# Moving the first output-projection weight half, the value tiles, the transposed-row buffers and one probability buffer inside the shared SBUF arena, and loading expert 1 earlier

A Trainium2 kernel in raw Bass, reviewed for correctness before it was run.

## The reference

~~~python
import math
import jax
import jax.numpy as jnp
from jax import lax
import numpy as np
D_MODEL = 1024
BATCH = 1
SEQ = 128
DEPTH = 2
DEC_BATCH = 1
DEC_SEQ = 512
PAST_LEN = 128
GRID_W = 64
POOL_WINDOWS = (2, 4, 8, 16)
POOL_GROUP = 128
POOL_WIDTH = POOL_GROUP * len(POOL_WINDOWS)
N_HEADS = 8
QK_NOPE = 64
QK_ROPE = 32
QK_HEAD = QK_NOPE + QK_ROPE
V_HEAD = 64
Q_RANK = 384
KV_RANK = 256
ATTN_WIDTH = N_HEADS * V_HEAD
MIX_WIDTH = POOL_WIDTH + ATTN_WIDTH
IN_WIDTH = POOL_WIDTH + Q_RANK + KV_RANK + QK_ROPE
N_EXPERTS = 16
N_GROUPS = 4
EXPERTS_PER_GROUP = N_EXPERTS // N_GROUPS
TOP_K = 2
D_EXPERT = 256
ROPE_BASE = 10000.0
EPS = 1e-6
Q_BLOCK = 128
kernel_name = 'hybrid_pool_mla_moe_diffusion_step'
def rms_norm(x, g):
    xf = x.astype(jnp.float32)
    y = xf * lax.rsqrt(jnp.mean(xf * xf, axis=-1, keepdims=True) + EPS)
    return (y * g.astype(jnp.float32)).astype(x.dtype)
def axial_rope(rows):
    row = jnp.repeat(jnp.arange(rows), GRID_W).astype(jnp.float32)
    col = jnp.tile(jnp.arange(GRID_W), rows).astype(jnp.float32)
    n_freq = QK_ROPE // 4
    inv = ROPE_BASE ** (-jnp.arange(n_freq, dtype=jnp.float32) / n_freq)
    ang = jnp.concatenate([row[:, None] * inv, col[:, None] * inv], axis=-1)
    return jnp.cos(ang)[:, None, :], jnp.sin(ang)[:, None, :]
def apply_rope(t, cos, sin):
    half = QK_ROPE // 2
    nope = t[..., :QK_NOPE]
    r1 = t[..., QK_NOPE:QK_NOPE + half].astype(jnp.float32)
    r2 = t[..., QK_NOPE + half:].astype(jnp.float32)
    rot = jnp.concatenate([r1 * cos - r2 * sin, r1 * sin + r2 * cos], axis=-1).astype(t.dtype)
    return jnp.concatenate([nope, rot], axis=-1)
def pool_mixer(u, pool_w, pool_scale):
    B, L, _ = u.shape
    uf = u.astype(jnp.float32)
    csum = jnp.concatenate([jnp.zeros((B, 1, POOL_WIDTH), jnp.float32), jnp.cumsum(uf, axis=1)], axis=1)
    t = jnp.arange(L)
    outs = []
    for g, w in enumerate(POOL_WINDOWS):
        lo = jnp.clip(t - w // 2, 0, L)
        hi = jnp.clip(t + w // 2, 0, L)
        sl = slice(g * POOL_GROUP, (g + 1) * POOL_GROUP)
        cg = csum[:, :, sl]
        mean = (cg[:, hi] - cg[:, lo]) / (hi - lo).astype(jnp.float32)[None, :, None]
        d = (mean - uf[:, :, sl]).astype(u.dtype)
        outs.append(d @ pool_w[g])
    return jnp.concatenate(outs, axis=-1) * pool_scale
def mla_keys(ckv, kr, w_ukv, k_norm_g):
    B, N, _ = ckv.shape
    kv = (ckv @ w_ukv).reshape(B, N, N_HEADS, QK_NOPE + V_HEAD)
    k_nope, v = kv[..., :QK_NOPE], kv[..., QK_NOPE:]
    k = jnp.concatenate([k_nope, jnp.broadcast_to(kr[:, :, None, :], (B, N, N_HEADS, QK_ROPE))], axis=-1)
    return rms_norm(k, k_norm_g), v
def attend(q, k, v):
    B, L, H, Dk = q.shape
    nb = L // Q_BLOCK
    qb = jnp.moveaxis(q.reshape(B, nb, Q_BLOCK, H, Dk), 1, 0)
    scale = 1.0 / math.sqrt(Dk)
    def block(qi):
        s = jnp.einsum('bqhd,bkhd->bhqk', qi, k, preferred_element_type=jnp.float32) * scale
        p = jax.nn.softmax(s, axis=-1).astype(v.dtype)
        return jnp.einsum('bhqk,bkhd->bqhd', p, v)
    o = lax.map(block, qb)
    return jnp.moveaxis(o, 0, 1).reshape(B, L, H * v.shape[-1])
def moe(h, router_w, router_b, w_gate, w_up, w_down):
    B, L, D = h.shape
    t = h.reshape(B * L, D)
    scores = jax.nn.sigmoid(jnp.dot(t, router_w, preferred_element_type=jnp.float32))
    sel = scores + router_b.astype(jnp.float32)
    grp_score = jnp.sum(lax.top_k(sel.reshape(-1, N_GROUPS, EXPERTS_PER_GROUP), TOP_K)[0], axis=-1)
    best = jnp.argmax(grp_score, axis=-1)
    in_group = (jnp.arange(N_EXPERTS) // EXPERTS_PER_GROUP)[None, :] == best[:, None]
    _, idx = lax.top_k(jnp.where(in_group, sel, -jnp.inf), TOP_K)
    wts = jnp.take_along_axis(scores, idx, axis=-1)
    wts = wts / jnp.sum(wts, axis=-1, keepdims=True)
    gates = jnp.sum(jax.nn.one_hot(idx, N_EXPERTS, dtype=jnp.float32) * wts[..., None], axis=1).astype(h.dtype)
    a = jnp.einsum('td,edf->tef', t, w_gate)
    b = jnp.einsum('td,edf->tef', t, w_up)
    act = jax.nn.silu(a) * b * gates[:, :, None]
    return jnp.einsum('tef,efd->td', act, w_down).reshape(B, L, D)
def trunk_layer(x, cond, p, router_w, router_b, latent_ctx):
    B, L, _ = x.shape
    mod = (jax.nn.silu(cond) @ p['ada_w'] + p['ada_b'])[:, None, :]
    shift1, scale1, gate1, shift2, scale2, gate2 = jnp.split(mod, 6, axis=-1)
    h = rms_norm(x, p['norm1_g']) * (1 + scale1) + shift1
    proj = h @ p['w_in']
    u, cq, ckv, kr = jnp.split(proj, [POOL_WIDTH, POOL_WIDTH + Q_RANK, POOL_WIDTH + Q_RANK + KV_RANK], axis=-1)
    pool_out = pool_mixer(u, p['pool_w'], p['pool_scale'])
    ckv = rms_norm(ckv, p['kv_a_norm_g'])
    q = (rms_norm(cq, p['q_a_norm_g']) @ p['w_uq']).reshape(B, L, N_HEADS, QK_HEAD)
    q = rms_norm(q, p['q_norm_g'])
    k, v = mla_keys(ckv, kr, p['w_ukv'], p['k_norm_g'])
    if latent_ctx is not None:
        k_ctx, v_ctx, cos, sin = latent_ctx
        q = apply_rope(q, cos, sin)
        k = jnp.concatenate([k_ctx, apply_rope(k, cos, sin)], axis=1)
        v = jnp.concatenate([v_ctx, v], axis=1)
    attn = attend(q, k, v)
    x = x + gate1 * (jnp.concatenate([pool_out, attn], axis=-1) @ p['w_out'])
    h2 = rms_norm(x, p['norm2_g']) * (1 + scale2) + shift2
    x = x + gate2 * moe(h2, router_w, router_b, p['w_gate'], p['w_up'], p['w_down'])
    return x, ckv, kr
def setup_inputs(seed: int = 0) -> dict:
    key = jax.random.key(seed)
    ks = jax.random.split(key, 32)
    def nrm(k, shape, s):
        return jax.random.normal(k, shape, jnp.float32) * s
    def gain(k, shape):
        return 1.0 + 0.05 * jax.random.normal(k, shape, jnp.float32)
    return {
        'x_prompt': nrm(ks[0], (BATCH, SEQ, D_MODEL), 1.0),
        'x_sample': nrm(ks[1], (DEC_BATCH, DEC_SEQ, D_MODEL), 1.0),
        'cache_ckv': nrm(ks[2], (DEC_BATCH, DEPTH, PAST_LEN, KV_RANK), 1.0),
        'cache_krope': nrm(ks[3], (DEC_BATCH, DEPTH, PAST_LEN, QK_ROPE), 1.0),
        'c': nrm(ks[4], (DEC_BATCH, D_MODEL), 1.0),
        'c_ctx': nrm(ks[5], (D_MODEL,), 1.0),
        'ada_w': nrm(ks[6], (DEPTH, D_MODEL, 6 * D_MODEL), 0.5 * D_MODEL ** -0.5),
        'ada_b': nrm(ks[7], (DEPTH, 6 * D_MODEL), 0.02),
        'norm1_g': gain(ks[8], (DEPTH, D_MODEL)),
        'norm2_g': gain(ks[9], (DEPTH, D_MODEL)),
        'w_in': nrm(ks[10], (DEPTH, D_MODEL, IN_WIDTH), D_MODEL ** -0.5),
        'pool_w': nrm(ks[11], (DEPTH, len(POOL_WINDOWS), POOL_GROUP, POOL_GROUP), POOL_GROUP ** -0.5),
        'pool_scale': gain(ks[12], (DEPTH, POOL_WIDTH)),
        'q_a_norm_g': gain(ks[13], (DEPTH, Q_RANK)),
        'w_uq': nrm(ks[14], (DEPTH, Q_RANK, N_HEADS * QK_HEAD), Q_RANK ** -0.5),
        'kv_a_norm_g': gain(ks[15], (DEPTH, KV_RANK)),
        'w_ukv': nrm(ks[16], (DEPTH, KV_RANK, N_HEADS * (QK_NOPE + V_HEAD)), KV_RANK ** -0.5),
        'q_norm_g': gain(ks[17], (DEPTH, QK_HEAD)),
        'k_norm_g': gain(ks[18], (DEPTH, QK_HEAD)),
        'w_out': nrm(ks[19], (DEPTH, MIX_WIDTH, D_MODEL), MIX_WIDTH ** -0.5),
        'router_w': nrm(ks[20], (D_MODEL, N_EXPERTS), D_MODEL ** -0.5),
        'router_b': nrm(ks[21], (N_EXPERTS,), 0.01),
        'w_gate': nrm(ks[22], (DEPTH, N_EXPERTS, D_MODEL, D_EXPERT), D_MODEL ** -0.5),
        'w_up': nrm(ks[23], (DEPTH, N_EXPERTS, D_MODEL, D_EXPERT), D_MODEL ** -0.5),
        'w_down': nrm(ks[24], (DEPTH, N_EXPERTS, D_EXPERT, D_MODEL), D_EXPERT ** -0.5),
    }
def reference(x_prompt, x_sample, cache_ckv, cache_krope, c, c_ctx, ada_w, ada_b, norm1_g, norm2_g, w_in, pool_w,
              pool_scale, q_a_norm_g, w_uq, kv_a_norm_g, w_ukv, q_norm_g, k_norm_g, w_out, router_w, router_b,
              w_gate, w_up, w_down):
    rows = x_sample.shape[1] // GRID_W
    cos, sin = axial_rope(rows)
    y_prompt, y_sample = x_prompt, x_sample
    ckv_list, kr_list = [], []
    for l in range(DEPTH):
        p = dict(ada_w=ada_w[l], ada_b=ada_b[l], norm1_g=norm1_g[l], norm2_g=norm2_g[l], w_in=w_in[l],
                 pool_w=pool_w[l], pool_scale=pool_scale[l], q_a_norm_g=q_a_norm_g[l], w_uq=w_uq[l],
                 kv_a_norm_g=kv_a_norm_g[l], w_ukv=w_ukv[l], q_norm_g=q_norm_g[l], k_norm_g=k_norm_g[l],
                 w_out=w_out[l], w_gate=w_gate[l], w_up=w_up[l], w_down=w_down[l])
        y_prompt, ckv, kr = trunk_layer(y_prompt, c_ctx[None, :], p, router_w, router_b, None)
        ckv_list.append(ckv)
        kr_list.append(kr)
        k_ctx, v_ctx = mla_keys(cache_ckv[:, l], cache_krope[:, l], w_ukv[l], k_norm_g[l])
        y_sample, _, _ = trunk_layer(y_sample, c, p, router_w, router_b, (k_ctx, v_ctx, cos, sin))
    new_ckv = jnp.stack(ckv_list, axis=1)
    new_krope = jnp.stack(kr_list, axis=1)
    return (y_prompt, y_sample, new_ckv, new_krope)
_drawn_inputs = setup_inputs
def setup_inputs(seed=0):
    import zlib
    import numpy as np
    out = dict(_drawn_inputs(seed))
    spreads = {}
    factors = {'cache_ckv': 2.916,
     'cache_krope': 5.507,
     'q_a_norm_g': 6.488,
     'q_norm_g': 8.0,
     'k_norm_g': 8.0}
    for name, (base, spread) in spreads.items():
        noise = np.random.default_rng([zlib.crc32(name.encode()), seed]).standard_normal(out[name].shape)
        drawn = base * np.exp(spread * noise) if base else spread * noise
        out[name] = jnp.asarray(drawn.astype(out[name].dtype))
    for name, factor in factors.items():
        out[name] = (out[name] * factor).astype(out[name].dtype)
    return out
~~~

## The kernel before

This version passed the check below.

Parts that the change does not touch are left out, as marked.

~~~python
from contextlib import ExitStack
import numpy as np
import concourse.bass as bass
from concourse import mybir
F32 = mybir.dt.float32
F16 = mybir.dt.float16
I32 = mybir.dt.int32
U32 = mybir.dt.uint32
ALU = mybir.AluOpType
ACT = mybir.ActivationFunctionType
AX = mybir.AxisListType
P = 128
DEPTH = 2
D = 1024
DC = D // P
SEQ, DEC = 128, 512
NT = (SEQ + DEC) // P
NTOK = NT * P
GRID_W = 64
WINDOWS = (2, 4, 8, 16)
NG = len(WINDOWS)
POOLW = NG * P
H = 8
NOPE, ROPE, VH = 64, 32, 64
QH = NOPE + ROPE
QR, KVR = 384, 256
QC, KC = QR // P, KVR // P
INW = POOLW + QR + KVR + ROPE
NE, EG, GE = 16, 4, 4
DE = 256
EPS = 1e-6
ROOT = D ** -0.5
SCALE = 1.0 / float(np.sqrt(QH))
NKT = NT + 1
NLK = NKT - 1
CTX = NKT - 1
NPIECE = 6
HALF = 512
CH = 32
NSTEP = 19
TILES = [(c_ * CH, CH) for c_ in range(P // CH)]
QUEUE = [0, 1, 1, 2]
FIRST_CHUNKS = P // CH
NSTEP_MIN = 2 * NTOK // P
NCHUNK = FIRST_CHUNKS * NSTEP
NQ = 3
NSLOT = NSTEP * P
RING = 5
PIECE = D
NPIECES = 6
USED_0 = 4
EARLY = [[0, 1], list(range(NT))]
DIAG = [(), (3, 4)]
NGRP = H
UNITS = [(1 + 2 * (g_ % 2) + i_, 2 * (g_ // 2) + hh_, g_) for g_ in range(NGRP) for i_ in range(2) for hh_ in range(2)]
NU = len(UNITS)
LAST_OF = {UNITS[n][2]: n for n in range(NU)}
PV_AT = {LAST_OF[g_] + 4: g_ for g_ in range(NGRP)}
GAP = 16
PW = GAP + SEQ + GAP + DEC + GAP
CTX0, LAT0 = GAP, GAP + SEQ + GAP
STEPS = NT + NG
TURNS = []
# ... lines 64 to 71 left out
TURN_AT = [{name: i for i, name in enumerate(order)} for order in TURNS]
NTURN = len(TURNS[0])
GROUPS = [(0, 0), (0, 1), (0, 2), (1, 0), (1, 1), (1, 2)]
LAYER_GROUPS = [[1, 2, 3], [4, 5]]
ADA_PACE = (1.1, 1.3)
ADA_AT = [{int(s_ * pace): divmod(s_, DC + 2) for s_ in range(len(gs_) * (DC + 2))}
          for gs_, pace in zip(LAYER_GROUPS, ADA_PACE)]
def constants():
# ... lines 80 to 98 left out
    col = np.tile(np.arange(GRID_W), rows).astype(np.float32)
# ... lines 100 to 109 left out
    put("edge", np.tile(edge.reshape(1, -1), (P, 1)))
# ... lines 111 to 115 left out
    half("upto", i[:, None] <= i[None, :])
    half("ones16", np.ones((P, P)))
    half("row", np.tile(i[None, :] + 1, (P, 1)))
    half("step", np.tile(np.arange(NSTEP)[None], (P, 1)))
    half("token", np.arange(NT)[None] * P + i[:, None])
    put("ones", np.ones((P, P), np.float32))
    put("lower", np.tile((i[:4, None] > i[None, :4]).astype(np.float32).reshape(1, -1), (P, 1)))
    half("chunk", np.tile(np.arange(NCHUNK)[None], (P, 1)))
    least = np.tile((np.arange(NTOK // CH) * CH).astype(np.float32), (NE, 1))
    least[:, 0] = -1
    least[1::2, 1] = -1
    least[0, 0:FIRST_CHUNKS] = -1
    half("least", np.tile(least.reshape(1, -1), (P, 1)))
    put("mhalf", np.full((P, 8), -0.5, np.float32))
    return np.concatenate(cols, 1), at
def step_kernel(nc, x_prompt, x_sample, cache_ckv, cache_krope, c, c_ctx, ada_w, ada_b, norm1_g, norm2_g, w_in, pool_w,
                pool_scale, q_a_norm_g, w_uq, kv_a_norm_g, w_ukv, q_norm_g, k_norm_g, w_out, router_w, router_b,
                w_gate, w_up, w_down, consts, y_prompt, y_sample, new_ckv, new_krope, const_at):
    es = ExitStack()
    with es:
        def sb(name, shape, dt=F32):
            return es.enter_context(nc.sbuf_tensor(name, shape, dt))
        def sem(name):
            return es.enter_context(nc.semaphore(name))
        x = sb("x", [P, NT, D])
        actT = sb("actT", [P, DC, NTOK])
        big = sb("big", [P, 39552])
        cst = sb("cst", [P, sum(n for _, n in const_at.values())])
        part_s = sb("part_s", [P, HALF])
        bias_s = sb("bias_s", [P, HALF])
        condT = sb("condT", [P, DC, 32])
        gcol = sb("gcol", [P, DC, 2])
        scol = sb("scol", [P, DC, 2])
        gn1 = sb("gn1", [P, DC])
        g2col = sb("g2col", [P, DC, 2])
        s2col = sb("s2col", [P, DC, 2])
        gn2 = sb("gn2", [P, DC])
        off2 = sb("off2", [2, 2, NE])
        off = sb("off", [P, 2, NE])
        mask16 = sb("mask16", [P, NT, NE], F16)
        rw = sb("rw", [P, DC, NE])
        rb = sb("rb", [P, NE])
        gq = sb("gq", [P, QH])
        gk = sb("gk", [P, QH])
        pscale = sb("pscale", [P, NG])
        kr = sb("kr", [P, NKT, ROPE])
        krr = sb("krr", [P, NKT, ROPE])
        ss = sb("ss", [P, 2 * NT])
        rs = sb("rs", [P, 2 * NT])
        head_ss = sb("head_ss", [P, 2, 2, H])
        head_rs = sb("head_rs", [P, 2, 2, H])
        kr_ss = sb("kr_ss", [P, NKT])
        low_ss = sb("low_ss", [P, NT, 2])
        low_rs = sb("low_rs", [P, NT, 2])
        nmax = sb("nmax", [P, 2])
        mx = sb("mx", [P, 2])
        esum = sb("esum", [P, NU + H])
        rsum = sb("rsum", [P, 2])
        mx_c, nmax_c, rsum_c = (sb(n, [P, H]) for n in ("mx_c", "nmax_c", "rsum_c"))
        slot_i = sb("slot_i", [P, 2 * NT], U32)
        gates2 = sb("gates2", [P, 2 * NT])
        fin_s = sb("fin", [P, NE], I32)
        def k_(name):
            a, n = const_at[name]
            return cst[:, a:a + n]
        def k16(name):
            return k_(name).bitcast(F16)
        ident = k_("ident")
        def view(t, lo, shape):
            n = int(np.prod(shape))
            v = t[:, lo:lo + n]
            if len(shape) == 2:
                return v.rearrange("p (a b) -> p a b", b=shape[1])
            if len(shape) == 3:
                return v.rearrange("p (a b c) -> p a b c", b=shape[1], c=shape[2])
            return v
        def at(lo, *shape):
            return view(big, lo, shape)
        crow = part_s[0:16, 0:P]
        class Views:
            pass
        def layer_views(l):
            vw = Views()
            vw.win_q = at(12288, DC, INW - POOLW)
            vw.wukv = at(17664, KC, H * (NOPE + VH))
            vw.wuq = at(19712, QC, H * QH)
            vw.win_p = at(24576, DC, POOLW)
            vw.u = at(12288, NG, PW)
            vw.pa, vw.pb = at(12288 + NG * PW, PW), at(12288 + (NG + 1) * PW, PW)
            vw.pw = at(12288 + NG * PW, NG, P)
            vw.wo = [at(16416, DC, HALF), at(24576, DC, HALF)]
            vw.comb = [at(D * i, D) for i in range(2 * NT)]
            vw.qT = at(0, H, NTOK)
            vw.kT = at(6144, H, NKT * P)
            vw.V = [at(22016 + H * VH * i, H * VH) for i in range(CTX)] + [at(5120, H * VH)]
            vw.probT_c = at(20512, H, P)
            vw.S, vw.G, vw.gain = at(0, 2, D), at(2048, 2, D), at(4096, D)
            vw.out_s = [at(5120 + HALF * i, HALF) for i in range(2)]
            vw.xT = [at(22016 + D * i, DC, P) for i in range(2)]
            return vw
        lay = [layer_views(l) for l in range(DEPTH)]
        cqT = [at(28672 + 384 * i, QC, P) for i in range(2)]
        ckvT = [at(29440 + 256 * i, KC, P) for i in range(2)]
        cn = [at(29952 + 640 * i, QR + KVR) for i in range(2)]
        qn = at(31232, H, QH)
        kn = at(32000, H, QH)
        xn = [at(32768 + D * i, D) for i in range(2)]
        sq_x = at(34816, D)
        ss2 = at(35328, 2 * NT)
        gqa, gkva = at(35840, QR), at(36224, KVR)
        cache_n, ckv_keep = at(36480, KVR), at(36736, KVR)
        rq = [at(36992 + 128 * i, H, 16) for i in range(4)]
        sq_q, sq_k, sq_kr = at(37504, H, QH), at(38272, H, NOPE), at(38784, ROPE)
        sq_cq, sq_ckv = at(38816, QR), at(39200, KVR)
        rope_t = at(39456, 2, ROPE)
        first_w = [at(2048 * k if k < 6 else 28672 + 2048 * (k - 6), 4, HALF) for k in range(DC)]
        ada_ring = [at(28672 + 2048 * i, 4, HALF) for i in range(2)]
        prob = [at(32768 + 640 * i, NLK, P) for i in range(3)] + [at(20512, NLK, P)]
        prob_c = at(34688, H, P)
        flat = actT[:, :, :].rearrange("p a b -> p (a b)")
        probT = [flat[:, 0:2 * NLK * 2 * P].rearrange("p (a k n) -> p a k n", a=2, n=2 * P),
                 big[:, 34688:34688 + 2 * NLK * 2 * P].rearrange("p (a k n) -> p a k n", a=2, n=2 * P)]
        rwg = at(37248, DC * 2, NE).rearrange("p (k c) e -> p k c e", c=2)
        rw32 = at(37248, DC, 2 * NE)
        gate = at(37504, 2, D)
        wring = at(0, RING, 6144)
        wg = [at(6144 * s, DC * DE) for s in range(RING)]
        wu = [at(6144 * s + 2048, DC * DE) for s in range(RING)]
        wd = [at(6144 * s + 4096, 2, D) for s in range(RING)]
        parts = [None,
                 [flat[:, 0:PIECE], flat[:, 2 * PIECE:3 * PIECE], flat[:, 3 * PIECE:4 * PIECE]],
                 [flat[:, PIECE:2 * PIECE], at(30720, PIECE), at(30720 + PIECE, PIECE)]]
        fin = fin_s[:, :]
        def slot_of(e):
            return (e + 1) % RING
        def used_at(n, i):
            return n * NPIECES + (i + 1 + USED_0)
        def used_in(steps, i):
            return steps * NPIECES + (i + 1 + USED_0 - NPIECES)
        def landed(l, e):
            return 16 * (NE * l + e + 1)
        rt = 28672
        sel_s = view(big, rt, (NT * EG, GE))
        sig = view(big, rt + 80, (NT * EG, GE))
        lgt = view(big, rt + 2750, (NT, NE))
        cmp8 = view(big, rt + 160, (NT * EG, GE, 2 * GE))
        wsel = view(big, rt + 800, (NT * EG, GE))
        rank = view(big, rt + 880, (NT * EG, GE))
        gsc = view(big, rt + 960, (NT, EG))
        gcmp8 = view(big, rt + 980, (NT, EG, 2 * EG))
        best = view(big, rt + 1140, (NT, EG))
        gts = view(big, rt + 1240, (NT, NE))
        den = view(big, rt + 1320, (NT,))
        hot = view(big, rt + 1330, (2, NT, NE))
        slot1 = view(big, rt + 1490, (NT, NE))
        pick = view(big, rt + 1570, (2, NT))
        least = view(big, rt + 160, (NE, NTOK // CH))
        nb = view(big, rt + 1670, (NE,))
        endb = view(big, rt + 1690, (NE,))
        startx = view(big, rt + 1710, (NE + 1,))
        ecmp = view(flat, 0, (NCHUNK, NE))
        ecnt = flat[:, NCHUNK * NE:NCHUNK * (NE + 1)]
        tile_e = view(flat, 1400, (NQ, NSTEP))
        cut0, cut1, both, to_a, to_b0, to_b3 = (flat[:, 1500 + NSTEP * i:1500 + NSTEP * (i + 1)] for i in range(6))
        start_m = big[:, rt + 1740:rt + 1740 + NE + 1].bitcast(U32)
        at_one = view(big, rt + 1760, (NE,))
        at_two = view(big, rt + 1780, (NE + 1,))
        single = view(big, rt + 1800, (NE + 1,))
        shift = view(big, rt + 1820, (NE,))
        tail = view(big, rt + 1840, (NE,))
        shift2 = view(big, rt + 1860, (NE,))
        head = view(big, rt + 2040, (NE,))
        in_tail = view(big, rt + 1880, (NT, NE))
        moved = view(big, rt + 1960, (NT, NE))
        idx = big[:, 35600:35600 + NSTEP].bitcast(U32)
        eland = big[:, 35620:35620 + NQ * NSTEP].bitcast(I32)
        eslot = big[:, 35700:35700 + NQ * NSTEP].bitcast(I32)
        is_ctx = big[:, 35780:35780 + NSTEP]
        is_ctx1 = big[:, 35800:35801]
        n_more_s = big[:, 35802:35803].bitcast(I32)
        slot_0 = big[:, rt + 2710:rt + 2713].bitcast(F16)[:, 0:NT]
        slot_p = big[:, rt + 2690:rt + 2695].bitcast(F16)
        slot_q = big[:, rt + 2700:rt + 2705].bitcast(F16)
        onep = big[:, rt + 2840:rt + 3480].bitcast(F16).rearrange("p (j n) -> p j n", n=P)
        oneb = big[:, rt + 3480:rt + 3480 + 2 * NT * NSTEP // 2].bitcast(F16).rearrange("p (j n) -> p j n", n=NSTEP)
        part_l = [view(big, rt + 3700 + P * i, (P,)) for i in range(2)]
        slot_a = big[:, rt + 3610:rt + 3620].bitcast(U32)
        slot_b = big[:, rt + 3620:rt + 3630].bitcast(U32)
        prod = view(big, rt + 2520, (2, NT, NE))
        rel, gates_e = big[:, 37376:37376 + 2 * NT], big[:, 37386:37386 + 2 * NT]
        slot_e = big[:, 37396:37396 + 2 * NT].bitcast(U32)
        lim = big[:, 37406:37407]
        hot_e = [part_s[:, t * P:(t + 1) * P] if t < 4 else big[:, 37248:37376] for t in range(NT)]
        hot_b = [bias_s[:, t * P:(t + 1) * P] if t < 4 else big[:, 35072:35200] for t in range(NT)]
        hotT = [flat[:, 4096 + t * P:4096 + (t + 1) * P] for t in range(NT)]
        diag_e = {t: flat[:, 4736 + i * P:4736 + (i + 1) * P] for i, t in enumerate(DIAG[-1])}
        def early_rows_of(l, t, w):
            i = 2 * EARLY[l].index(t) + w
            if i == 0:
                return xn[0]
            if l == 0:
                return flat[:, 0:D] if i == 1 else lay[l].comb[i]
            if i == 1:
                return at(35840, D)
            return at((i - 2) * D, D) if i < 6 else at(6144 + (i - 6) * D, D)
        xg = xn[0]
        xgT = flat[:, 4096:5120].rearrange("p (k n) -> p k n", n=P)
        yb = xn[1]
# ... lines 324 to 326 left out
        bank = [es.enter_context(nc.psum_tensor(f"bank{i}", [P, HALF], F32)) for i in range(4, 8)]
        pair = [es.enter_context(nc.psum_tensor(f"pair{i}", [P, 2 * HALF], F32)) for i in range(2)]
# ... lines 329 to 344 left out
        h2_rows = nc.dram_tensor("h2_rows", [NTOK, D], F32, kind="Internal").ap()
        y_rows = nc.dram_tensor("y_rows", [NSLOT, D], F32, kind="Internal").ap()
        mod_rows = nc.dram_tensor("mod_rows", [len(GROUPS), 2, 2 * D], F32, kind="Internal").ap()
# ... lines 348 to 393 left out
        s_pv, s_oc = lsem("s_pv", 1 + NGRP), lsem("s_oc", 1 + NGRP // 2)
        op_mm, op_g, op_x = (lsem(n, 2 * NT) for n in ("op_mm", "op_g", "op_x"))
        r_mask, r_tot, r_slot, r_fin = (lsem(n, 1) for n in (
            "r_mask", "r_tot", "r_slot", "r_fin"))
# ... lines 398 to 404 left out
        ctx_of = lambda t: 0 if t == 0 else 1
        key_tile = lambda t: CTX if t == 0 else t
        KV_ORDER = [0] + [key_tile(t) for t in range(NT)]
        G_ORDER = list(reversed(range(NG)))
        block = es.enter_context(nc.Block())
        @block.sync
        def _(sp):
            L = lambda s: passed(s, l)
# ... lines 413 to 457 left out
                sp.dma_start(vw.win_p[:, :, :], w_in[l, :, 0:POOLW].rearrange("(k p) n -> p k n", p=P)).then_inc(ld_winp, 16)
                sp.dma_start(pscale[:, :], pool_scale[l].rearrange("(g p) -> p g", p=P),
                             allow_slow_non_contiguous=True).then_inc(ld_winp, 16)
            sp.dma_start(crow[0:8], c_ctx.rearrange("(k p) -> k p", p=P)).then_inc(ld_cond, 16)
            sp.dma_start(crow[8:16], c.rearrange("b (k p) -> (b k) p", p=P)).then_inc(ld_cond, 16)
            sp.dma_start(cst[:, :], consts).then_inc(ld_cond, 16)
            load_bias(0)
            for k in range(DC):
                if k == 2:
                    sp.dma_start(x[:, 0, :], x_prompt[0]).then_inc(ld_first[1], 16)
                    sp.dma_start(gn1[:, :], norm1_g[0].rearrange("(k p) -> p k", p=P), allow_slow_non_contiguous=True)\
                      .then_inc(ld_gn1, 16)
                sp.dma_start(first_w[k], ada_rows(0, k)).then_inc(ld_first[k // 2], 16)
            load_layer(0, lambda e: None)
            sp.dma_start(rw[:, :, :], router_w.rearrange("(k p) e -> p k e", p=P)).then_inc(ld_route, 16)
            sp.dma_start(rb[:, :], router_b.rearrange("(a e) -> a e", a=1).broadcast_to([P, NE])).then_inc(ld_route, 16)
            rest = y_rows[NSTEP_MIN * P:, :].rearrange("(t p) (a n) -> p t a n", p=P, n=P)
            sp.wait_ge(ld_cond, 16 * 3)
            for t in range(NSTEP - NSTEP_MIN):
                sp.dma_start(rest[:, t], ident.unsqueeze(1).broadcast_to([P, DC, P])).then_inc(y_fill, 16)
            for l in range(DEPTH):
                def load_ada(gi, k):
                    sp.wait_ge(ada_used, gi * DC + k - 1)
                    sp.dma_start(ada_ring[k % 2], ada_rows(gi, k)).then_inc(ld_ada[k % 2], 16)
                def rows_out(gi):
                    layer, g = GROUPS[gi]
                    if g == 0:
                        return
                    sp.wait_ge(ada_ev, gi + 1)
                    for c2 in range(2):
                        sp.dma_start(mod_rows[gi, c2].rearrange("(j n) -> j n", n=HALF), part_s[c2:P:32, :])\
                          .then_inc(mod_st, 16)
                def spread(dst, gi, lo, count):
                    for c2 in range(2):
                        row = mod_rows[gi, c2, lo:lo + D].rearrange("(a n) -> a n", a=1)
                        sp.dma_start(dst[:, c2, :], row.broadcast_to([P, D])).then_inc(count, 16)
                vw = lay[l]
                sp.wait_ge(t_mm, L(t_mm) + NTURN)
                if l == 0:
                    sp.wait_ge(ada_cs, 1)
                    sp.dma_start(gn1[:, :], norm1_g[1].rearrange("(k p) -> p k", p=P), allow_slow_non_contiguous=True)\
                      .then_inc(ld_gn1, 16)
                for n, gi in enumerate(LAYER_GROUPS[l]):
                    load_ada(gi, 0)
                    load_ada(gi, 1)
                    if n > 0:
                        rows_out(gi - 1)
                    load_bias(gi)
                    for k in range(2, DC):
                        load_ada(gi, k)
                sp.wait_ge(pool_d, L(pool_d) + NG)
                sp.dma_start(vw.pw[:, :, :], pool_w[l].rearrange("g p n -> p g n")).then_inc(ld_pw, 16)
                for h in range(2):
                    sp.dma_start(vw.wo[h][:, :, :], w_out[l, :, h * HALF:(h + 1) * HALF]
                                 .rearrange("(k p) n -> p k n", p=P)).then_inc(ld_wo[h], 16)
                    if h == 0:
                        sp.wait_ge(mod_st, 64 * l + 32)
                        sp.wait_ge(c_x, NT * l)
                        spread(gate, 3 * l + 1, 0, ld_gate)
                rows_out(LAYER_GROUPS[l][-1])
                sp.wait_ge(s_sc, L(s_sc) + NU)
                sp.wait_ge(mod_st, 64 * (l + 1))
                spread(vw.S, 3 * l + 1, D, ld_sg)
                spread(vw.G, 3 * l + 2, 0, ld_sg)
                sp.dma_start(vw.gain, norm2_g[l].rearrange("(a n) -> a n", a=1).broadcast_to([P, D])).then_inc(ld_sg, 16)
                b_t, b_ta, b_td, b_sil, b_act, b_at, b_atc, b_sel, b_yd, used, b_st, *w_s = by_layer[l]
                def load_expert(e):
                    s = slot_of(e)
                    if e >= RING:
                        steps = sp.value_load(fin[0:1, e - RING:e - RING + 1], min_val=1, max_val=NSTEP)
                        sp.wait_ge(used, used_in(steps, 1))
                    if e > 0:
                        sp.wait_ge(ld_wg, landed(l, e - 1))
                    sp.dma_start(wg[s], w_gate[l, e].rearrange("(p k) n -> p (k n)", k=DC)).then_inc(ld_wg, 16)
                    if e >= RING:
                        sp.wait_ge(used, used_in(steps, 3))
                    if e > 0:
                        sp.wait_ge(ld_wu, landed(l, e - 1))
                    sp.dma_start(wu[s], w_up[l, e].rearrange("(p k) n -> p (k n)", k=DC)).then_inc(ld_wu, 16)
                    if e >= RING:
                        sp.wait_ge(used, used_in(steps, 5))
                    if e > 0:
                        sp.wait_ge(ld_wd, landed(l, e - 1))
                    sp.dma_start(wd[s][:, :, :], w_down[l, e].rearrange("(k p) n -> p k n", p=P)).then_inc(ld_wd, 16)
                def expert_done(e):
                    steps = sp.value_load(fin[0:1, e:e + 1], min_val=1, max_val=NSTEP)
                    sp.wait_ge(used, used_in(steps, 5))
                load_expert(0)
                sp.wait_ge(pool_d, L(pool_d) + NG)
                sp.wait_ge(pool_mm, L(pool_mm) + NG)
                sp.wait_ge(op_mm, L(op_mm) + 2 * NT - 1)
                load_expert(1)
                sp.wait_ge(op_g, L(op_g) + 2 * NT)
                spread(gate, 3 * l + 2, D, ld_gate)
                sp.wait_ge(r_pt, L(r_pt) + NT)
                sp.wait_ge(moe_in[l], 16)
                load_expert(2)
                sp.wait_ge(op_x, L(op_x) + 2 * NT)
                sp.wait_ge(r_gate, L(r_gate) + 1)
                sp.wait_ge(r_slot, L(r_slot) + 1)
                load_expert(3)
                load_expert(4)
                sp.wait_ge(r_fin, L(r_fin) + 1)
                for e in range(RING, NE):
                    load_expert(e)
                if l + 1 < DEPTH:
                    load_layer(l + 1, expert_done)
            done = (DEPTH - 1) * NT
            for t in range(NT):
                dst = y_prompt[0] if t == 0 else y_sample[0, (t - 1) * P:t * P, :]
                if t < NT - 1:
                    sp.wait_ge(c_x, done + t + 1)
                    sp.dma_start(dst, x[:, t, :]).then_inc(out_done, 16)
                else:
                    sp.wait_ge(e_y, 2 * DEPTH + 1)
                    sp.dma_start(dst[:, 0:HALF], x[:, t, 0:HALF]).then_inc(out_done, 16)
                    sp.wait_ge(c_x, done + t + 1)
                    sp.dma_start(dst[:, HALF:D], x[:, t, HALF:D]).then_inc(out_done, 16)
            sp.wait_ge(out_done, (DEPTH + NT + 1) * 16)
        @block.tensor
        def _(pe):
            mm, tr = nc.tensor.matmul, nc.tensor.transpose
            L = lambda s: passed(s, l)
            l = 0
            pe.wait_ge(ld_cond, 16 * 3)
            tr(a7[:, 0:16], crow, ident[0:16, 0:16]).then_inc(cond_t, 1)
            pe.wait_ge(cond_s, 1)
            def ada_step(gi, k):
                if gi == 0:
                    if k % 2 == 0:
                        pe.wait_ge(ld_first[k // 2], 48 if k == 2 else 32)
                    w = first_w[k]
                else:
                    pe.wait_ge(ld_ada[k % 2], ((gi - 1) * (DC // 2) + k // 2 + 1) * 16)
                    w = ada_ring[k % 2]
                    if k == 0:
                        pe.wait_ge(ada_ev, gi)
                        pe.wait_ge(k_sq, L(k_sq) + NT + 1)
                        pe.wait_ge(v_cp, L(v_cp) + NT + 1)
                        pe.wait_ge(k_rd, L(k_rd) + NT + 1)
                        if GROUPS[gi][1] == 2:
                            pe.wait_ge(col2_ev, L(col2_ev) + 1)
                        elif GROUPS[gi] == (1, 0):
                            pe.wait_ge(col2_ev, 2)
                for j in range(4):
                    m = mm(a7[32 * j:32 * j + 32, :], condT[:, k, :], w[:, j, :], start=(k == 0), stop=(k == DC - 1),
                           tile_position=(0, 32 * j), skip_group_check=True)
                m.then_inc(ada_used, 1)
                if k == DC - 1:
                    pe.wait_ge(ada_used, gi * DC + DC)
                    pe.sem_inc(ada_mm, 1)
            def ada_columns(gi):
                pe.wait_ge(ada_ev, gi + 1)
                for k in range(4):
                    m = mm(a7[:, 8 * k:8 * k + 8], part_s[:, k * P:(k + 1) * P], k_("sel"), start=True, stop=True)
                m.then_inc(ada_col, 1)
            def stay_awake(dst, n):
                for _ in range(n):
                    mm(dst[:, :], ident, cst[:, 0:HALF], start=True, stop=True, skip_group_check=True)
            def early_rows(l):
                pe.wait_ge(e_tc, early_of(l + 1))
                for t in EARLY[l]:
                    if t == 4:
                        pe.wait_ge(c_x, passed(c_x, l) + 1)
                    for n in range(2):
                        dst, cols = early_bank(t)[n], slice(n * HALF, (n + 1) * HALF)
                        if t == 0:
                            pe.wait_ge(e_y, 2 * l + n + 1)
                        if t == 1:
                            pe.wait_ge(e_y, 2 * l + 2)
                        m = mm(dst, hotT[t], yb[:, cols], start=True, stop=t not in DIAG[l], skip_group_check=True)
                        if t not in DIAG[l]:
                            m.then_inc(e_mm, 1)
                for t in DIAG[l]:
                    pe.wait_ge(c_in[t][1], (l + 1) * 32)
                    for n in range(2):
                        mm(early_bank(t)[n], diag_e[t], early_rows_of(l, t, 1)[:, n * HALF:(n + 1) * HALF], start=False, stop=True,
                           skip_group_check=True).then_inc(e_mm, 1)
            for k in range(6):
                ada_step(0, k)
            for l in range(DEPTH):
                vw = lay[l]
                groups = LAYER_GROUPS[l]
                def turn(kind, n):
                    i = TURN_AT[l][kind, n]
                    if i > 0:
# ... lines 644 to 761 left out
                def ctx_scores(b):
# ... lines 763 to 768 left out
                    for i in range(4):
                        m = mm(ctx_bank[b][:, i * P:(i + 1) * P], vw.qT[0:QH, 4 * b + i, 0:P],
                               vw.kT[0:QH, 4 * b + i, CTX * P:NKT * P], start=True, stop=True)
                    m.then_inc(cx_sc, 1)
                def ctx_turn(b):
# ... lines 774 to 788 left out
                def scores(un):
# ... lines 790 to 800 left out
                    mm(dst[:, 0:HALF], q, vw.kT[0:QH, h, 0:HALF], start=True, stop=True)
                    m = mm(dst[:, HALF:NLK * P], q, vw.kT[0:QH, h, HALF:NLK * P], start=True, stop=True)
                    m.then_inc(s_sc, 1)
                def turn_prob(un):
# ... lines 805 to 808 left out
                    else:
                        pe.wait_ge(s_pta, L(s_pta) + un)
                    for k in range(NLK):
                        if k == 3 and un > 0:
                            pe.wait_ge(s_ptb, L(s_ptb) + un)
                        dst = tb4[:, k * P:(k + 1) * P] if k < 3 else tb5[:, (k - 3) * P:(k - 2) * P]
                        m = tr(dst, prob[un % 4][:, k, :], ident)
                    m.then_inc(s_pt, 1)
                def weigh(g):
                    if g < 0:
                        pe.wait_ge(cx_ptc, L(cx_ptc) + 2)
                        for h in range(H):
                            m = mm(o6[VH * (h % 2):VH * (h % 2) + VH, (h // 2) * P:(h // 2 + 1) * P],
                                   vw.V[CTX][:, h * VH:(h + 1) * VH], vw.probT_c[:, h, :], start=True, stop=True,
                                   tile_position=(0, VH * (h % 2)), skip_group_check=True)
                        m.then_inc(s_pv, 1)
                        return
# ... lines 826 to 828 left out
                    if half == 0:
                        pe.wait_ge(s_oc, L(s_oc) + 1 + hp)
                    for kt in range(NLK):
                        for hh in range(2):
                            h = 2 * hp + hh
                            m = mm(o6[VH * hh:VH * hh + VH, half * 2 * P:(half + 1) * 2 * P], vw.V[kt][:, h * VH:(h + 1) * VH],
                                   probT[g % 2][:, hh, kt, :], start=(kt == 0), stop=(kt == NLK - 1),
                                   tile_position=(0, VH * hh), skip_group_check=True)
                    m.then_inc(s_pv, 1)
                def ada_columns2(i):
# ... lines 839 to 888 left out
                def part_logits(t, n):
# ... lines 890 to 894 left out
                    for i in range(4):
                        m = mm(o6[32 * i:32 * i + 32, (t % 4) * P:(t % 4 + 1) * P], rw32[:, 4 * n + i, :],
                               vw.xT[t % 2][:, 4 * n + i, :], start=(n == 0), stop=(n == 1), tile_position=(0, 32 * i),
                               skip_group_check=True)
                    if n == 1:
# ... lines 900 to 918 left out
                for j in range(2 * NT):
# ... lines 920 to 926 left out
                    for k in order:
# ... lines 928 to 930 left out
                        if k == 4 and j > 0:
# ... lines 932 to 935 left out
                            if j >= 4 and j % 2 == 0:
                                sum_logits((j - 4) // 2)
                        m = mm(dst, actT[:, k, t * P:(t + 1) * P], vw.wo[n][:, k, :], start=(k == order[0]), stop=(k == order[-1]))
                    m.then_inc(op_mm, 1)
                    if j == 0:
                        pe.wait_ge(off_s, L(off_s) + 1)
# ... lines 942 to 1053 left out
        def _(act):
            f = nc.scalar.activation
            L = lambda s: passed(s, l)
# ... lines 1057 to 1069 left out
            for l in range(DEPTH):
# ... lines 1071 to 1113 left out
                def kv_read(j):
# ... lines 1115 to 1123 left out
                    for n in range(2):
                        m = f(vw.V[kt][:, n * 256:(n + 1) * 256].rearrange("p (h d) -> p h d", d=VH),
                              kv_bank[n][:, :].rearrange("p (h d) -> p h d", d=P)[:, :, NOPE:P], ACT.Copy)
                    m.then_inc(v_cp, 1)
# ... lines 1128 to 1139 left out
                for s in range(STEPS):
# ... lines 1141 to 1149 left out
                    if s == 0:
                        act.wait_ge(in_act, L(in_act) + 1)
                        act.dma_start(new_krope[0, l], kr[:, CTX, :]).then_inc(out_done, 16)
                    if s == 1:
                        act.wait_ge(keep_s, L(keep_s) + 1)
# ... lines 1155 to 1176 left out
                def ctx_copy(b):
                    act.wait_ge(cx_pt, L(cx_pt) + b + 1)
                    f(vw.probT_c[:, 4 * b:4 * b + 4, :], (tb4, tb5)[b][:, :].rearrange("p (k n) -> p k n", n=P), ACT.Copy)\
                        .then_inc(cx_ptc, 1)
                def exps(un):
                    act.wait_ge(s_mx, L(s_mx) + un + 1)
                    if un >= 4:
                        act.wait_ge(s_pt, L(s_pt) + un - 3)
                    f(prob[un % 4][:, :, :], score_bank(un)[:, 0:NLK * P].rearrange("p (k n) -> p k n", n=P), ACT.Exp,
                      bias=nmax[:, un % 2:un % 2 + 1], scale=SCALE, accum_out=esum[:, un:un + 1]).then_inc(s_exp, 1)
                def prob_evac(un):
# ... lines 1188 to 1221 left out
                def evac_x(j):
# ... lines 1223 to 1226 left out
                    m = 2 if j == 2 * NT - 1 else 4
                    f(vw.xT[t % 2][:, 4 * n:4 * n + m, :],
                      tb4[:, 0:m * P].rearrange("p (k n) -> p k n", n=P), ACT.Copy).then_inc(xt_a, 1)
                def half_squares(j):
# ... lines 1231 to 1313 left out
                act.sem_inc(b_st, 16)
                act.wait_ge(op_mm, L(op_mm) + 2 * NT)
                act.sem_inc(w_a, NPIECES - 1)
                rows_copy(1)
# ... lines 1318 to 1324 left out
        def _(pool):
            tt, ts = nc.gpsimd.tensor_tensor, nc.gpsimd.tensor_scalar
            mhalf = k_("mhalf")
            L = lambda s: passed(s, l)
# ... lines 1329 to 1481 left out
        def _(ve):
# ... lines 1483 to 1485 left out
            L = lambda s: passed(s, l)
# ... lines 1487 to 1535 left out
            for l in range(DEPTH):
# ... lines 1537 to 1564 left out
                def evac_x(j):
# ... lines 1566 to 1569 left out
                    m = 2 if j == 2 * NT - 1 else 0
                    v.tensor_copy(vw.xT[t % 2][:, 4 * n + m:4 * n + 4, :],
                                  tb5[:, m * P:HALF].rearrange("p (k n) -> p k n", n=P)).then_inc(xt_d, 1)
                def low_norm(t):
# ... lines 1574 to 1721 left out
                def maxes(un):
                    ve.wait_ge(s_sc, L(s_sc) + un + 1)
                    link(v.tensor_reduce(mx[:, un % 2:un % 2 + 1], score_bank(un)[:, 0:NLK * P], AX.X, ALU.max))
                    if un >= 2:
                        ve.wait_ge(s_exp, L(s_exp) + un - 1)
                    v.tensor_scalar(nmax[:, un % 2:un % 2 + 1], mx[:, un % 2:un % 2 + 1], -SCALE, None, ALU.mult)\
                        .then_inc(s_mx, 1)
                def normalise(un):
# ... lines 1730 to 1732 left out
                    link(v.reciprocal(rsum[:, un % 2:un % 2 + 1], esum[:, un:un + 1]))
                    p = prob[un % 4][:, :, :]
                    v.tensor_scalar(p, p, rsum[:, un % 2:un % 2 + 1], None, ALU.mult).then_inc(s_nm, 1)
                def prob_evac(un):
# ... lines 1737 to 1742 left out
                    c0 = ((t - 1) % 2) * P
                    v.tensor_copy(probT[g % 2][:, h % 2, 3:NLK, c0:c0 + P],
                                  tb5[:, 0:2 * P].rearrange("p (k n) -> p k n", n=P)).then_inc(s_ptb, 1)
                def columns2_out(i):
# ... lines 1747 to 1831 left out
                for j in range(2 * NT):
# ... lines 1833 to 1835 left out
                    if j == 8:
                        scale_logits(2).then_inc(r_l, 1)
                        link(select(2, 2, 3))
                    ve.wait_ge(op_mm, L(op_mm) + j + 1)
                    if j >= 2:
                        ve.wait_ge(op_x, L(op_x) + j - 1)
# ... lines 1842 to 2043 left out
def kernel(**inputs):
# ... lines 2045 to 2050 left out
    ins = {n: nc.dram_tensor(n, a.shape, mybir.dt.from_np(a.dtype), kind="ExternalInput").ap()
           for n, a in arrays.items()}
    outs = {n: nc.dram_tensor(n, s, F32, kind="ExternalOutput").ap() for n, s in OUTS.items()}
# ... lines 2054 to 2056 left out
INS = ["x_prompt", "x_sample", "cache_ckv", "cache_krope", "c", "c_ctx", "ada_w", "ada_b", "norm1_g", "norm2_g", "w_in",
       "pool_w", "pool_scale", "q_a_norm_g", "w_uq", "kv_a_norm_g", "w_ukv", "q_norm_g", "k_norm_g", "w_out",
       "router_w", "router_b", "w_gate", "w_up", "w_down"]
OUTS = {"y_prompt": (1, SEQ, D), "y_sample": (1, DEC, D), "new_ckv": (1, DEPTH, SEQ, KVR),
        "new_krope": (1, DEPTH, SEQ, ROPE)}
~~~

## The change

The change lets expert 1's weights start loading before the output projection ends. The first half of `w_out` moves out of ring slot 2 (12288 to 18432) into slot 3. The value tiles and `xT` shift up by 512 columns to make room, and `probT_c` and `prob[3]` move to 16416. The wait on `op_mm` that protected the old place then moves down to stand before `load_expert(2)`, whose slot now holds that half of `w_out`.

~~~diff
--- before.py
+++ after.py
@@ -202,17 +202,17 @@
             vw.win_p = at(24576, DC, POOLW)
             vw.u = at(12288, NG, PW)
             vw.pa, vw.pb = at(12288 + NG * PW, PW), at(12288 + (NG + 1) * PW, PW)
             vw.pw = at(12288 + NG * PW, NG, P)
-            vw.wo = [at(16416, DC, HALF), at(24576, DC, HALF)]
+            vw.wo = [at(18432, DC, HALF), at(24576, DC, HALF)]
             vw.comb = [at(D * i, D) for i in range(2 * NT)]
             vw.qT = at(0, H, NTOK)
             vw.kT = at(6144, H, NKT * P)
-            vw.V = [at(22016 + H * VH * i, H * VH) for i in range(CTX)] + [at(5120, H * VH)]
-            vw.probT_c = at(20512, H, P)
+            vw.V = [at(22528 + H * VH * i, H * VH) for i in range(CTX)] + [at(5120, H * VH)]
+            vw.probT_c = at(16416, H, P)
             vw.S, vw.G, vw.gain = at(0, 2, D), at(2048, 2, D), at(4096, D)
             vw.out_s = [at(5120 + HALF * i, HALF) for i in range(2)]
-            vw.xT = [at(22016 + D * i, DC, P) for i in range(2)]
+            vw.xT = [at(22528 + D * i, DC, P) for i in range(2)]
             return vw
         lay = [layer_views(l) for l in range(DEPTH)]
         cqT = [at(28672 + 384 * i, QC, P) for i in range(2)]
         ckvT = [at(29440 + 256 * i, KC, P) for i in range(2)]
@@ -229,9 +229,9 @@
         sq_cq, sq_ckv = at(38816, QR), at(39200, KVR)
         rope_t = at(39456, 2, ROPE)
         first_w = [at(2048 * k if k < 6 else 28672 + 2048 * (k - 6), 4, HALF) for k in range(DC)]
         ada_ring = [at(28672 + 2048 * i, 4, HALF) for i in range(2)]
-        prob = [at(32768 + 640 * i, NLK, P) for i in range(3)] + [at(20512, NLK, P)]
+        prob = [at(32768 + 640 * i, NLK, P) for i in range(3)] + [at(16416, NLK, P)]
         prob_c = at(34688, H, P)
         flat = actT[:, :, :].rearrange("p a b -> p (a b)")
         probT = [flat[:, 0:2 * NLK * 2 * P].rearrange("p (a k n) -> p a k n", a=2, n=2 * P),
                  big[:, 34688:34688 + 2 * NLK * 2 * P].rearrange("p (a k n) -> p a k n", a=2, n=2 * P)]
@@ -544,13 +544,13 @@
                     sp.wait_ge(used, used_in(steps, 5))
                 load_expert(0)
                 sp.wait_ge(pool_d, L(pool_d) + NG)
                 sp.wait_ge(pool_mm, L(pool_mm) + NG)
-                sp.wait_ge(op_mm, L(op_mm) + 2 * NT - 1)
                 load_expert(1)
                 sp.wait_ge(op_g, L(op_g) + 2 * NT)
                 spread(gate, 3 * l + 2, D, ld_gate)
                 sp.wait_ge(r_pt, L(r_pt) + NT)
+                sp.wait_ge(op_mm, L(op_mm) + 2 * NT - 1)
                 sp.wait_ge(moe_in[l], 16)
                 load_expert(2)
                 sp.wait_ge(op_x, L(op_x) + 2 * NT)
                 sp.wait_ge(r_gate, L(r_gate) + 1)
~~~

## The check

The check is the build for the chip, then a run in the instruction-level simulator with its race detector on. The run must end, and the outputs must be finite and agree with the reference within bounds. The ways it can end:

A. it passes
B. a data race: two accesses to the same memory (SBUF, PSUM or DRAM) that nothing orders, a PSUM bank conflict among them
C. a semaphore race: a wait that different increments can meet, or an increment or clear that is not ordered with a wait and can change what the wait sees
D. deadlock or hang: instructions wait on each other for ever, whether the build finds the cycle, the simulator stops, or the run times out
E. NaN or inf turns up in an output or on the way
F. wrong values: finite, but they differ from the reference by more than the check allows
G. a read of memory that was never written or still holds another tile's data, or an access out of bounds
H. the build refuses the kernel: no space, an operand or instruction that the hardware rules do not allow, or a check of the builder such as low-precision accumulation
I. the chip stops the program with an error

## The review, before the run

The arena `big` is carved by hand and no allocator checks the extents, so each moved view needs its end computed against every view alive at the same time. The constants are NT = 5, NKT = 6, NLK = 5, CTX = 5 and H * VH = 512.

**Value tiles (least trusted).** `vw.V = [at(22528 + H * VH * i, H * VH) for i in range(CTX)] + ...` makes five tiles.
- They cover 22528 to 25088. Before, they covered 22016 to 24576 and ended exactly where `win_p` and `wo[1]` begin.
- V[4] is now 24576 to 25088.
- `vw.win_p = at(24576, DC, POOLW)` and `vw.wo[1]` at 24576 both cover 24576 to 28672. V[4] is therefore the k = 0 block of each.

*V[4] against `wo[1]`.* PE reads V[4] in `weigh(g)` at kt = 4 for all eight groups. With `PV_AT = LAST_OF + 4`, the last groups are weighed at units 27, 31 and 35.

The sync queue loads `wo[1]` after these waits, and in layer 0 also one on `ada_cs`:
- `t_mm`;
- the `ada_used` waits of `load_ada`, with `rows_out` and `load_bias`;
- `pool_d`;
- `mod_st` at 64*l + 32;
- `c_x` at NT*l.

The last `load_ada` in layer 0 needs six steps of the third group. The sixth is step 25, at pace 1.1, so unit 27. In layer 1 it is step 15 at 1.3, so unit 19. No shown wait names `s_pv`, and even `sp.wait_ge(s_sc, L(s_sc) + NU)` comes after this load. The DMA can overwrite V[4] while groups 6 and 7 still have to read it. The Trainium skill ("The Big Picture") says engines synchronize only through semaphores, and here there is none. The old layout needed none because `wo[1]` covered only dead `win_p`.

*V[4] against `win_p`.* ACT writes V[4] in `kv_read`, the last entry of `KV_ORDER`. PE reads `win_p` for the pool projection, whose weights load late in `load_layer`. The turn order is not shown. If any pool turn comes after the last key turn, this is a second conflict, and k = 0 of the weight would hold values instead. Fixing the `wo[1]` order alone would not settle this one.

**`wo[0]`**, 18432 to 22528. It covers `wukv` and `wuq`, which are dead after `t_mm` reaches NTURN. It ends at V[0]. Safe.

**`xT`**, 22528 to 24576. It covers V[0] to V[3] and ends inside slot 3. It is used in the output projection as before, and `r_pt` precedes `load_expert(2)`. Safe.

**Moved `op_mm` wait.** Expert 2 has `slot_of(2)` = 3, 18432 to 24576, which now holds `wo[0]`. The wait for 2*NT - 1 precedes it and covers the last read of half 0 at j = 8. It adds no cycle, because the projection does not need expert 2.

**`prob[3]` and `probT_c`**, 16416 to 17440. They lie clear of `pb`, which ends at 16416, and over `win_q`, whose PE reads precede the scores. They are now inside slot 2, under `wd` of expert 1 (16384 to 18432). That load waits for `s_sc` at NU and `pool_mm` at NG. Unit 31 uses `prob[3]`, so this is safe only if the last pool matmul follows `turn_prob(31)` on PE. Those lines are not shown, so this is the second doubtful place.

**Counts, build and numerics.** No semaphore increment changes and no wait gets a new target. The highest moved address stays within 39552, shapes are unchanged and no operand rule is touched. Stale data would be finite.

If the race detector missed the overlap, the result would be wrong attention values: V[4] would carry rows of `w_out`.

Chances: A 2%, B 92%, C 1%, D 1%, E 0.5%, F 3%, G 0.3%, H 0.1%, I 0.1%.

Forecast: B

## The result

The version failed with a data race.

~~~text
RaceCondition: Single-core race (core 0)
WRITE(big) without proper synchronization with prior op READ(big) which is PE instruction #346, but this WRITE is only synchronized with PE instructions through #337.
Prior Instruction I-1409 :  PE Matmult wait:S[in_dve]>=7 out=[dt.float32@pair0_set:[[1024, 128], [1, 512]]] in=[dt.float32@actT_set+128:[[5120, 128], [1, 512]], dt.float32@big_set+24704:[[39552, 128], [1, 128]]] start_tensor_calc=True stop_tensor_calc=False tile_size=(128, 128) tile_position=(0, 0) 
Current Instruction I-5227 : ACT Activation out=[dt.float32@big_set+24576:[[39552, 128], [1, 256]]] in=[dt.float32@bank6_set+64:[[512, 128], [128, 4], [1, 64]], 0, 1, 0] func=ActivationFunctionType.Copy 
~~~

## The repair

A later version passed the same check. Against the failing version:

~~~diff
--- before.py
+++ after.py
@@ -201,19 +201,19 @@
             vw.wuq = at(19712, QC, H * QH)
             vw.win_p = at(24576, DC, POOLW)
             vw.u = at(12288, NG, PW)
             vw.pa, vw.pb = at(12288 + NG * PW, PW), at(12288 + (NG + 1) * PW, PW)
             vw.pw = at(12288 + NG * PW, NG, P)
             vw.wo = [at(18432, DC, HALF), at(24576, DC, HALF)]
             vw.comb = [at(D * i, D) for i in range(2 * NT)]
             vw.qT = at(0, H, NTOK)
             vw.kT = at(6144, H, NKT * P)
-            vw.V = [at(22528 + H * VH * i, H * VH) for i in range(CTX)] + [at(5120, H * VH)]
+            vw.V = [at(22528 + H * VH * i, H * VH) for i in range(CTX - 1)] + [at(5632, H * VH)] + [at(5120, H * VH)]
             vw.probT_c = at(16416, H, P)
             vw.S, vw.G, vw.gain = at(0, 2, D), at(2048, 2, D), at(4096, D)
             vw.out_s = [at(5120 + HALF * i, HALF) for i in range(2)]
             vw.xT = [at(22528 + D * i, DC, P) for i in range(2)]
             return vw
         lay = [layer_views(l) for l in range(DEPTH)]
         cqT = [at(28672 + 384 * i, QC, P) for i in range(2)]
         ckvT = [at(29440 + 256 * i, KC, P) for i in range(2)]
         cn = [at(29952 + 640 * i, QR + KVR) for i in range(2)]
~~~

## Why

The fault is one tile of the new value list. `vw.V = [at(22528 + H * VH * i, H * VH) for i in range(CTX)] + ...` puts V[4] at 22528 + 4 * 512 = 24576, ending at 25088. `vw.win_p = at(24576, DC, POOLW)` starts at the same column, so V[4] lies on its k = 0 block. The old base of 22016 made V[4] end at 24576, where `win_p` begins.

The message names this pair.

- **The write** is the ACT Copy to `big_set+24576`, 256 columns, read from `bank6_set+64`. That is the n = 0 half of the value copy in `kv_read`: `vw.V[kt][:, n * 256:(n + 1) * 256]`, with input columns starting at NOPE = 64. The address makes it tile 4, which is the last entry of `KV_ORDER`.
- **The read** is a PE matmul on `big_set+24704`, 128 columns. This is 24576 + 128, so k = 0 and columns 128 to 256 of `win_p`, the weights of pool group 1. Its other operand starts at `actT_set+128` and is 512 long, the sample tokens.
- **The overlap** is 24704 to 24832.

The read is PE instruction #346. The write is ordered only behind PE instructions through #337. So this pool matmul stands later in PE's order than anything ACT knew to be finished. In the simulated run the read came first, but nothing made it so. The old layout needed no such wait, because no value tile touched the pool weights.

The repair changes one line. Four tiles stay at 22528 and up, ending at 22528 + 4 * 512 = 24576. V[4] moves to 5632 to 6144. That is exactly the free gap: `qT` ends at 5120, the prompt's value tile takes 5120 to 5632, and `kT` starts at 6144. `out_s[1]` uses the same 512 columns later, as `out_s[0]` already shared columns with the prompt's tile, and the repaired version passed with this sharing.

This is a cure. The shared bytes are gone, and no wait was added and no check loosened.

The same line also ends the overlap of V[4] with `wo[1]`, which starts at 24576 too. Whether the late `wo[1]` DMA would have overwritten V[4] before its last read was not run: the failing run stopped earlier.

The new places of `wo[0]`, `probT_c`, `prob[3]` and `xT`, and the moved `op_mm` wait, are unchanged in the version that passed. None of them is the conflict itself, though the new end of `wo[0]` at 22528 is why the value tiles were shifted.

Three things stay open. The wait that brought ACT to #337 is not identified. Whether other pool groups conflict as well is not settled. Neither is whether the outputs would have come out wrong in the simulator's own timing.

## On a chip

It can do harm. The Trainium skill ("The Big Picture") says engines run in parallel and synchronize only through semaphores, so if ACT's copy lands before PE has read the k = 0 pool weights, the projection multiplies by value data and the results are silently wrong. Whether that order occurs on a chip was not run.

## The review in hindsight

The letter was right, and so was the step that decided it: computing the end of the moved value tiles, 22528 to 25088, and setting V[4] against both views at 24576.

The emphasis was less good. The review led with the `wo[1]` DMA. The run stopped on the pair it named second, the `kv_read` write against the PE read of `win_p`, which it left conditional on a pool turn coming after the last key turn. The turn order is in lines left out, so that condition could not be closed by reading.

The `wo[1]` timing, "so unit 27" and "so unit 19", took the keys of `ADA_AT` to be attention units, and no printed line shows that use. The claim may hold, but no run tested it.

The remark that ordering `wo[1]` alone would not settle the second conflict fits the result: the run stopped on that pair, and the repair moved the tile. The doubt about `prob[3]` under expert 1's weights came to nothing: the repaired version keeps that place and passed.

## What to carry to other kernels

When a run of tiles in a hand-carved arena shifts, compute the end of the last tile, not only the new base, and compare the columns it now covers with every view that includes any of them. Two views that met edge to edge needed no ordering on account of each other's bytes; once they overlap, any two accesses to the shared bytes of which at least one is a write must be ordered, DMAs included. Check each view that shares the address, since a weight early in the layer and another late in it can both collide with the same tile. If a free gap of the right size exists, moving the one tile there removes this conflict, but the new place needs the same check against every view that uses those columns at another time, as `out_s[1]` does here.
